# A change to a kernel

A Trainium2 kernel in Tile. Each change is traced through the code before it is run; then its result is given, and at the end why.

## The inputs

From the reference program:

~~~python
D_MODEL = 1024
BATCH = 1
SEQ = 1024
DEPTH = 1
CHUNK = 64
Q_BLOCK = 128
A_HEADS = 8
A_HEAD_DIM = 64
A_WIDTH = A_HEADS * A_HEAD_DIM
KV_LATENT = 128
IDX_HEADS = 8
IDX_DIM = 64
TOPK_MAX = 256
B_HEADS = 8
B_HEAD_DIM = 64
B_WIDTH = B_HEADS * B_HEAD_DIM
W_LORA = 64
A_LORA = 64
G_LORA = 128
D_FF = 4 * D_MODEL
RMS_EPS = 1e-6
GN_EPS = 64e-5
N_IN_A = A_WIDTH + KV_LATENT + IDX_HEADS * IDX_DIM + IDX_DIM + IDX_HEADS
N_IN_B = 3 * B_WIDTH + W_LORA + A_LORA + G_LORA
N_IN = N_IN_A + N_IN_B
MIX_WIDTH = A_WIDTH + B_WIDTH
kernel_name = 'hybrid_dsa_rwkv7_adaln_block'
_first_inputs = setup_inputs
~~~

The reference program's inputs, by name, type and shape:

~~~text
x: float32 [1, 1024, 1024]
c: float32 [1, 1024]
w_ada: float32 [1, 1024, 6144]
b_ada: float32 [1, 6144]
g_mix: float32 [1, 1024]
g_ffn: float32 [1, 1024]
w_in: float32 [1, 1024, 3016]
g_q: float32 [1, 64]
g_k: float32 [1, 64]
g_kv: float32 [1, 128]
w_uk: float32 [1, 128, 8, 64]
w_uv: float32 [1, 128, 8, 64]
mu_shift: float32 [1, 1792]
w0: float32 [1, 512]
w2: float32 [1, 64, 512]
a0: float32 [1, 512]
a2: float32 [1, 64, 512]
g2: float32 [1, 128, 512]
k_k: float32 [1, 512]
k_a: float32 [1, 512]
r_k: float32 [1, 8, 64]
ln_w: float32 [1, 512]
ln_b: float32 [1, 512]
w_out: float32 [1, 1024, 1024]
w_ff1: float32 [1, 1024, 4096]
w_ff2: float32 [1, 4096, 1024]
~~~

## The kernel

This version passes the check below. Parts that the changes do not touch are left out, as marked.

~~~python
import concourse.bass as bass
import concourse.tile as tile
from concourse import mybir
F32 = mybir.dt.float32
F32R = mybir.dt.float32r
BF16 = mybir.dt.bfloat16
I32 = mybir.dt.int32
AF = mybir.ActivationFunctionType
ALU = mybir.AluOpType
AX = mybir.AxisListType
PSUM = bass.MemoryType.PSUM
S = 1024
D = 1024
HALF = 512
FF = 4096
TOPK = 256
NEG = -1.0e30
EM05 = 0.6065306597126334
RMS_EPS = 1e-6
GN_EPS = 64e-5
LB = 1
SB = 2
UB = 4
OFF_B = 1224
C_Q, C_LAT, C_QI, C_KI = 0, 512, 640, 1152
PC = {}
_n = 0
for _name, _w in (("g_mix", 8), ("g_ffn", 8), ("b_ada", 48), ("c", 8), ("mu", 14), ("k_k", 4), ("k_a", 4),
                  ("r_k", 4), ("ln_w", 4), ("ln_b", 4), ("a0", 4), ("g_q", 1), ("g_k", 1), ("g_kv", 1)):
    PC[_name] = (_n, _w)
    _n += _w
NPC = _n
CC = {}
# ... lines 34 to 38 left out
NCC = _n
def make_consts():
    import numpy as np
    c = np.zeros((128, NCC), np.float32)
    def put(name, a):
        o, w = CC[name]
        c[:, o:o + w] = a
# ... lines 46 to 48 left out
    same = p[:, None] // 64 == p[None, :] // 64
# ... lines 50 to 70 left out
    put("cdiag", cd)
    return c
MARKS, MK = [], [None]
def body(tc, I, out, dbg=None):
    nc = tc.nc
    V, G, A, T = nc.vector, nc.gpsimd, nc.scalar, nc.tensor
    from contextlib import ExitStack
    ctx = ExitStack()
    def mmul(out, lhsT, rhs, start=True, stop=True, **kw):
        r = T.matmul(out, lhsT, rhs, start=start, stop=stop, **kw)
        if MK[0]:
            MARKS.append((MK[0], int(r.ins.name.split("-")[1])))
            MK[0] = None
        return r
    def mark(n):
        MK[0] = n
    cst = ctx.enter_context(tc.tile_pool(name="cst", bufs=1))
    per = ctx.enter_context(tc.tile_pool(name="per", bufs=1))
    wp = ctx.enter_context(tc.tile_pool(name="wp", bufs=2))
    hp = ctx.enter_context(tc.tile_pool(name="hp", bufs=1))
    dp_cm = tc.tile_pool(name="dp", bufs=1)
    dp = dp_cm.__enter__()
    pm = ctx.enter_context(tc.tile_pool(name="pm", bufs=1, space=PSUM))
    BANKS = dict(mm=2, dx=1, f=2, c=2, o=1)
    def pst(tag):
        return pm.tile([128, 512], F32, name="ps_" + tag, tag=tag, bufs=BANKS[tag])
    con = cst.tile([128, NCC], F32, name="con")
    prm = cst.tile([128, NPC], F32, name="prm")
    nc.sync.dma_start(prm, I["prm"])
    nc.sync.dma_start(con, I["con"])
    def C(name, a=0, b=None):
        o, w = CC[name]
        return con[:, o + a:o + (w if b is None else b)]
    def P(name, a=0, b=None):
        o, w = PC[name]
        return prm[:, o + a:o + (w if b is None else b)]
    ident = C("ident")
    ones128 = cst.tile([128, 128], F32, name="ones128")
    V.memset(ones128, 1.0)
    epsr = cst.tile([128, 1], F32, name="epsr")
    V.memset(epsr, RMS_EPS)
    epsg = cst.tile([128, 1], F32, name="epsg")
    V.memset(epsg, GN_EPS)
    dmat = cst.tile([128, 128], BF16, name="dmat")
    V.tensor_copy(dmat, C("dmat"))
    nsl = cst.tile([128, 8, 128], BF16, name="nsl")
    for h in range(8):
        G.tensor_scalar(nsl[:, h, :], ident, -2.0 * 2.0 ** -(h + 1), 1.0, ALU.mult, ALU.mult)
    omu = cst.tile([128, 14], F32, name="omu")
    V.tensor_scalar(omu, P("mu"), -1.0, 1.0, ALU.mult, ALU.add)
    oka = cst.tile([128, 4], F32, name="oka")
    V.tensor_scalar(oka, P("k_a"), -1.0, 1.0, ALU.mult, ALU.add)
    gqk = cst.tile([128, 1], F32, name="gqk")
    V.tensor_tensor(gqk, P("g_q"), P("g_k"), ALU.mult)
    V.tensor_scalar(gqk, gqk, 0.125, None, ALU.mult)
    w2a = cst.tile([65, 512], F32, name="w2a")
    nc.sync.dma_start(w2a[0:64], I["w2"])
    nc.sync.dma_start(w2a[64:65], I["w0"])
    a2w = cst.tile([128, 512], F32, name="a2w")
    nc.sync.dma_start(a2w[64:128], I["a2"])
    g2w = cst.tile([128, 512], F32, name="g2w")
    nc.sync.dma_start(g2w, I["g2"])
    mod = per.tile([128, 48], F32, name="mod")
    lastp = per.tile([128, 2, 14], F32, name="lastp")
    V.memset(lastp[:, 0, :], 0.0)
    Hst = [per.tile([128, 2, 64], F32, name=f"H{j}") for j in range(4)]
    for j in range(4):
        V.memset(Hst[j], 0.0)
    wn = [per.tile([128, 4, 8], F32, name=f"wn{i}") for i in range(2)]
# ... lines 140 to 142 left out
    rkvd = tc.dram_tile([12, 128, S], F32, name="rkvd")
    xwd = tc.dram_tile([128, S], F32, name="xwd")
    sgd = tc.dram_tile([128, S], F32, name="sgd")
    rnd = [tc.dram_tile([8, S], F32, name=f"rnd{i}") for i in range(3)]
    ssd = [tc.dram_tile([8, S], F32, name=f"ssd{i}") for i in range(3)]
    qid = tc.dram_tile([4, 128, S], F32, name="qid")
    kid = tc.dram_tile([64, S], F32, name="kid")
    vd = tc.dram_tile([S, 512], F32, name="vd")
    csil = cst.tile([128, 8, 32], F32, name="csil")
    V.memset(csil, 0.0)
    A.activation(csil[:, :, 0], P("c"), AF.Silu)
    g1 = per.tile([128, 16], F32, name="g1")
    def modulation(j, rp, bufs):
        mark('mod')
        pc = pst("dx")
        for nb in range(8):
            raw = rp.tile([128, 8, 128], F32, name="wraw", tag="wraw", bufs=bufs)
            col = j * 1024 + nb * 128
            nc.sync.dma_start(raw, I["w_ada"][:, col:col + 128].rearrange("(k p) n -> p k n", p=128))
            ps = pst("mm")
            for k in range(8):
                g = k % 4
                mmul(ps[32 * g:32 * g + 32, 0:128], csil[:, k, :], raw[:, k, :], start=(k < 4), stop=(k >= 4),
                     tile_position=(0, 32 * g))
            row = wp.tile([128, 128], F32, name="mrow", tag="mrow", bufs=2)
            A.copy(row, ps[:, 0:128])
            mmul(pc[:, nb:nb + 1], row, ones128[:, 0:1])
        V.tensor_tensor(mod[:, 8 * j:8 * j + 8], pc[:, 0:8], P("b_ada", 8 * j, 8 * j + 8), ALU.add)
    def mod_scale(n):
        sc = mod[:, 8:16] if n == 0 else mod[:, 32:40]
        gg = P("g_mix") if n == 0 else P("g_ffn")
        V.scalar_tensor_tensor(g1[:, 8 * n:8 * n + 8], sc, 1.0, gg, ALU.add, ALU.mult)
    def h_tiles(hp=hp):
        hh = hp.tile([128, 8, HALF], F32R, name="hh", tag="hh", bufs=1)
        hl = hp.tile([128, 8, HALF], F32R, name="hl", tag="hl", bufs=1)
        return hh, hl
    def norm_in(hf, xp, nb, tag):
        mark('norm%d' % hf)
        hh, hl = h_tiles()
        for tt in range(4):
            xin = xp.tile([128, D], F32, name="xin", tag="xin", bufs=nb)
            nc.sync.dma_start(xin, I["x"][hf * HALF + tt * 128:hf * HALF + tt * 128 + 128, :])
            jk = dp.tile([128, D], BF16, name="njk", tag="shy", bufs=2)
            ss = dp.tile([128, 2], F32, name="nss", tag="nss", bufs=2)
            A.activation(jk, xin, AF.Square, accum_out=ss[:, 0:1])
            A.activation(ss[:, 1:2], ss[:, 0:1], AF.Sqrt, scale=1.0 / D, bias=epsr)
            V.reciprocal(ss[:, 1:2], ss[:, 1:2])
            V.tensor_scalar(xin, xin, ss[:, 1:2], None, ALU.mult)
            for kk in range(2):
                ps = pst(tag)
                for k in range(4):
                    T.transpose(ps[:, k * 128:(k + 1) * 128], xin[:, (kk * 4 + k) * 128:(kk * 4 + k + 1) * 128], ident)
                v = xp.tile([128, 4, 128], F32, name="nv", tag="nv", bufs=nb)
                for k in range(4):
                    kx = kk * 4 + k
                    V.tensor_scalar(v[:, k, :], ps[:, k * 128:k * 128 + 128], g1[:, kx:kx + 1], mod[:, kx:kx + 1],
                                    ALU.mult, ALU.add)
                dst = (slice(None), slice(kk * 4, kk * 4 + 4), slice(tt * 128, tt * 128 + 128))
                A.copy(hh[dst], v)
                G.tensor_tensor(hl[dst], v, hh[dst].bitcast(F32), ALU.subtract)
        return hh, hl
    def load_xT(hf, xp):
        xT = xp.tile([128, 8, HALF], F32, name="xT", tag="xT", bufs=1)
        for tt in range(4):
            for kk in range(2):
                xin = xp.tile([128, HALF], F32, name="xin2", tag="s2", bufs=SB)
                row = hf * HALF + tt * 128
                nc.sync.dma_start(xin, I["x"][row:row + 128, kk * 512:kk * 512 + 512])
                ps = pst("dx")
                for k in range(4):
                    T.transpose(ps[:, k * 128:(k + 1) * 128], xin[:, k * 128:(k + 1) * 128], ident)
                A.copy(xT[:, kk * 4:kk * 4 + 4, tt * 128:tt * 128 + 128], ps.rearrange("p (k t) -> p k t", k=4))
        return xT
    def norm_T(xT, n, xp, hp):
        ps = pst("dx")
        for k in range(8):
            sq = xp.tile([128, HALF], F32, name="sq", tag="s2", bufs=SB)
            A.activation(sq, xT[:, k, :], AF.Square)
            g = k % 4
            mmul(ps[32 * g:32 * g + 32, :], ones128[:, 0:32], sq, start=(k < 4), stop=(k >= 4),
                 tile_position=(0, 32 * g))
        part = xp.tile([128, HALF], F32, name="part", tag="s2", bufs=SB)
        A.copy(part, ps)
        ps2 = pst("dx")
        mmul(ps2, C("sel"), part)
        rn = xp.tile([128, HALF], F32, name="rn", tag="rn", bufs=1)
        A.activation(rn, ps2, AF.Sqrt, scale=1.0 / D, bias=epsr)
        V.reciprocal(rn, rn)
        hh, hl = h_tiles(hp)
        for k in range(8):
            v = xp.tile([128, HALF], F32, name="hv", tag="s2", bufs=SB)
            V.tensor_tensor(v, xT[:, k, :], rn, ALU.mult)
            V.tensor_scalar(v, v, g1[:, 8 * n + k:8 * n + k + 1], mod[:, 24 * n + k:24 * n + k + 1], ALU.mult, ALU.add)
            A.copy(hh[:, k, :], v)
            V.tensor_tensor(hl[:, k, :], v, hh[:, k, :].bitcast(F32), ALU.subtract)
        return hh, hl
    def load_w(w, row0, nk, col0, M):
        raw = wp.tile([128, 8, 128], F32, name="wraw", tag="wraw", bufs=2)
        nc.sync.dma_start(raw[:, 0:nk, 0:M],
                          w[row0:row0 + nk * 128, col0:col0 + M].rearrange("(k p) n -> p k n", p=128))
        hi = wp.tile([128, 8, 128], F32R, name="whi", tag="whi", bufs=2)
        lo = wp.tile([128, 8, 128], F32R, name="wlo", tag="wlo", bufs=2)
        A.copy(hi[:, 0:nk, 0:M], raw[:, 0:nk, 0:M])
        G.tensor_tensor(lo[:, 0:nk, 0:M], raw[:, 0:nk, 0:M], hi[:, 0:nk, 0:M].bitcast(F32), ALU.subtract)
        return hi, lo
    def dense(w, row0, nk, col0, M, rh, rl):
        hi, lo = load_w(w, row0, nk, col0, M)
        ps = pst("mm")
        for k in range(nk):
            mmul(ps[0:M], hi[:, k, 0:M], rh(k), start=(k == 0), stop=False)
            mmul(ps[0:M], hi[:, k, 0:M], rl(k), start=False, stop=False)
            mmul(ps[0:M], lo[:, k, 0:M], rh(k), start=False, stop=(k == nk - 1))
        return ps
    def proj(hf, hT, col0, M):
        return dense(I["w_in"], 0, 8, col0, M, lambda k: hT[0][:, k, :], lambda k: hT[1][:, k, :])
    def shifted(hf, hT, mi, col0, dst=None):
        ps = proj(hf, hT, OFF_B + col0, 128)
        t1 = dp.tile([128, HALF], F32, name="sh1", tag="sh1", bufs=2)
        A.activation(t1, ps, AF.Identity, scale=omu[:, mi:mi + 1])
        y = dst if dst is not None else dp.tile([128, HALF], F32, name="shy", tag="shy", bufs=2)
        mu = P("mu", mi, mi + 1)
        V.scalar_tensor_tensor(y[:, 1:HALF], ps[:, 0:HALF - 1], mu, t1[:, 1:HALF], ALU.mult, ALU.add)
        V.scalar_tensor_tensor(y[:, 0:1], lastp[:, hf, mi:mi + 1], mu, t1[:, 0:1], ALU.mult, ALU.add)
        if hf == 0:
            A.copy(lastp[:, 1, mi:mi + 1], ps[:, HALF - 1:HALF])
        return y
    def stat(ps, src, j):
        mmul(ps[0:8, :], C("ind", 8 * j, 8 * j + 8), src, start=(j == 0), stop=(j == 3))
    def inverse(ps, i, sl, floor, scale, bias):
        st = dp.tile([8, HALF], F32, name="stt", tag="fsq", bufs=2)
        A.copy(st, ps[0:8, :])
        nc.sync.dma_start(ssd[i][:, sl], st)
        r = dp.tile([128, 32], F32, name="sti", tag="sti", bufs=2)
        nc.sync.dma_start(r, ssd[i][:, sl].rearrange("r (q n) -> r q n", n=32))
        A.activation(r, r, AF.Sqrt, scale=scale, bias=bias)
        if floor:
            V.tensor_scalar(r, r, floor, None, ALU.max)
        V.reciprocal(r, r)
        nc.sync.dma_start(rnd[i][:, sl].rearrange("r (q n) -> r q n", n=32), r)
    def spread(dst, i, j, sl):
        for h in range(2):
            nc.sync.dma_start(dst[h * 64:h * 64 + 64], rnd[i][2 * j + h:2 * j + h + 1, sl].to_broadcast([64, HALF]))
    def rwkv_proj(hf, hT):
        mark('bproj%d' % hf)
        sl = slice(hf * HALF, hf * HALF + HALF)
        pss = pst("dx")
        for i, nm in ((1, "k"), (0, "r"), (2, "v")):
            if i == 0:
                y = shifted(hf, hT, 0, 1536)
                A.activation(y[0:64], y[0:64], AF.Tanh)
                nc.sync.dma_start(xwd[:, sl], y)
                y = shifted(hf, hT, 1, 1664)
                A.activation(y, y, AF.Sigmoid)
                nc.sync.dma_start(sgd[:, sl], y)
            for j in range(4):
                y = shifted(hf, hT, 2 + i * 4 + j, i * 512 + j * 128)
                nc.sync.dma_start(rkvd[i * 4 + j, :, sl], y)
                if i == 1:
                    sq = dp.tile([128, HALF], F32, name="fsq", tag="fsq", bufs=2)
                    A.activation(sq, y, AF.Square, scale=P("k_k", j, j + 1))
                    stat(pss, sq, j)
            if i == 1:
                inverse(pss, 0, sl, 1e-12, 1.0, 0.0)
    def c3(x):
        return x.rearrange("p (c t) -> p c t", t=64)
    def flat(x):
        return x.rearrange("p a b -> p (a b)")
    def rwkv_feat(hf, j, L4, bd, gp, rp):
        mark('feat%d%d' % (hf, j))
        tw, xa, sg = L4
        sl = slice(hf * HALF, hf * HALF + HALF)
        def tmp(nm, tag=None, bufs=1):
            return rp.tile([128, HALF], F32, name=nm, tag=tag or nm, bufs=bufs)
        rT, kT = tmp("rT"), tmp("kT")
        v2 = rp.tile([128, 8, 2, 64], F32, name="v2", tag="v2", bufs=1)
# ... lines 318 to 321 left out
        KR, Lb = (gp.tile([128, 8, 2, 64], F32, name=n, tag=n, bufs=2) for n in ("KR", "Lb"))
        WC = gp.tile([128, 8], F32, name="WC", tag="WC", bufs=2)
        bvs = gp.tile([128, HALF], F32, name="bvs", tag="bvs", bufs=3)
        sig = rp.tile([128, 4, 128], F32, name="sig", tag="wincl", bufs=1)
        ps = pst("f")
# ... lines 327 to 336 left out
        A.activation(aT, pa, AF.Sigmoid, bias=P("a0", j, j + 1))
        kp = tmp("kp")
        A.activation(kp, aT, AF.Identity, scale=P("k_a", j, j + 1), bias=oka[:, j:j + 1])
# ... lines 340 to 351 left out
        A.activation(wi, pw, AF.Exp, scale=-EM05)
        A.activation(wr, pw, AF.Exp, scale=EM05)
# ... lines 354 to 362 left out
        BKs = rp.tile([128, 8, 2, 64], F32, name="BKs", tag="BKs", bufs=1)
        wcb = WC.unsqueeze(2).to_broadcast([128, 8, 64])
        G.tensor_tensor(BKs[:, :, 0, :], c3(Bh), wcb, ALU.mult)
        G.tensor_tensor(BKs[:, :, 1, :], c3(Kh), wcb, ALU.mult)
        return dict(KR=KR, Lb=Lb, WC=WC, bvs=bvs, Kh=Kh, BKs=BKs, v2=v2, **{n: t[j % len(t)] for n, t in bd.items()})
    def gram(src, KR, dst, tag):
        for u in (0, 4):
            pz = pst(tag)
            for c in range(4):
                cc = u + c
                for h in range(2):
                    r = slice(h * 64, h * 64 + 64)
                    mmul(pz[r, c * 128:c * 128 + 128], src[r, cc * 64:cc * 64 + 64], flat(KR[r, cc, :, :]),
                         tile_position=(h * 64, h * 64))
            V.tensor_tensor(dst[:, u:u + 4, :, :].rearrange("p a b c -> p a (b c)"),
                            pz.rearrange("p (a b) -> p a b", a=4),
                            C("zmask").unsqueeze(1).to_broadcast([128, 4, 128]), ALU.mult)
    def rwkv_feat2(hf, j, R, gp):
        R["Mt"] = Mt = gp.tile([128, 8, 2, 64], F32, name="Mt", tag="Mt", bufs=1)
        R["BKn"] = BKn = gp.tile([128, 8, 128], F32, name="BKn", tag="BKn", bufs=1)
        R["UV"] = UV = gp.tile([128, 8, 128], F32, name="UV", tag="UV", bufs=1)
        gram(R["Kh"], R["KR"], Mt, "c")
        for u in (0, 4):
# ... lines 386 to 388 left out
            pn3 = pn.rearrange("p (a b) -> p a b", a=4)
            A.copy(UV[64:128, u:u + 4, :], pn3[64:128])
            for h in range(2):
                r = slice(h * 64, h * 64 + 64)
                A.copy(R["Vbd"][r, u:u + 4, h, :], pn3[r, :, h * 64:h * 64 + 64])
        for u in (0, 4):
            pn = pst("c")
            for c in range(4):
                T.transpose(pn[:, c * 128:c * 128 + 128], flat(R["BKs"][:, u + c, :, :]), ident)
            A.copy(BKn[:, u:u + 4, :], pn.rearrange("p (a b) -> p a b", a=4))
    def rwkv_inv(hf, j, R, rp):
        mark('inv%d%d' % (hf, j))
        Lb, TT = R["Lb"], R["TT"]
        Ld = rp.tile([128, 8, 32], F32, name="Ld", tag="Ld", bufs=1)
        for qd in range(4):
            o = 32 * (qd % 2)
            r = slice(32 * qd, 32 * qd + 32)
            (A.copy if qd % 2 else V.tensor_copy)(Ld[r], Lb[r, :, 0, o:o + 32])
        Lu = rp.tile([128, 32, 32], F32, name="Lu", tag="Lu", bufs=1)
        V.transpose(Lu, Ld.rearrange("p u t -> p t u").unsqueeze(2).to_broadcast([128, 32, 4, 8]))
        Y = rp.tile([128, 32, 8], F32, name="Y", tag="Y", bufs=1)
        V.tensor_copy(Y.rearrange("p a b -> p (a b)"), C("yinit"))
        tmp = rp.tile([128, 128], F32, name="ytmp", tag="ytmp", bufs=1)
# ... lines 412 to 423 left out
        AT = rp.tile([128, 8, 32], F32, name="AT", tag="AT", bufs=1)
# ... lines 425 to 428 left out
        Gs = rp.tile([128, 8, 32], F32, name="Gs", tag="Gs", bufs=1)
        for u in range(8):
            for par in range(2):
                r0 = 64 * par
                mmul(pg[r0 + 32:r0 + 64, u * 32:u * 32 + 32], Lb[r0:r0 + 32, u, 0, 32:64], AT[r0:r0 + 32, u, :],
                     tile_position=(r0, r0 + 32))
        for par in range(2):
            r = slice(64 * par + 32, 64 * par + 64)
            A.copy(Gs[r].rearrange("p a b -> p (a b)"), pg[r, 0:256])
        pf = pst("c")
        for u in range(8):
            for par in range(2):
                r0 = 64 * par
                mmul(pf[r0:r0 + 32, u * 32:u * 32 + 32], Gs[r0 + 32:r0 + 64, u, :], TT[r0 + 32:r0 + 64, u, 32:64],
                     tile_position=(r0 + 32, r0))
        for par in range(2):
            r = slice(64 * par, 64 * par + 32)
            A.copy(TT[r, :, 32:64], pf[r, 0:256].rearrange("p (a b) -> p a b", b=32))
    def rwkv_chain(hf, j, R, rp):
        mark('chain%d%d' % (hf, j))
        KR, Lb, Mt, BKn, UV, Vbd, WC, TT = (R[n] for n in ("KR", "Lb", "Mt", "BKn", "UV", "Vbd", "WC", "TT"))
        H, Xb, Ub = Hst[j], R["Xb"], R["Ub"]
        On = rp.tile([128, 4, 2, 64], F32, name="On", tag="On", bufs=2)
        for c in range(8):
            px, pu, ph = pst("o"), pst("c"), pst("c")
            mmul(px[:, 0:128], flat(Mt[:, c, :, :]), flat(Vbd[:, c, :, :]), start=True, stop=False,
                 skip_group_check=True)
            mmul(px[:, 0:128], flat(KR[:, c, :, :]), flat(H), start=False, stop=False, skip_group_check=True)
            for h in range(2):
                V.tensor_copy(Xb[h * 64:h * 64 + 64, h, :], px[0:64, h * 64:h * 64 + 64])
            mmul(pu[0:64, 0:128], TT[:, c, :], flat(Xb))
            V.tensor_copy(UV[0:64, c, :], pu[0:64, 0:128])
            for h in range(2):
                A.copy(Ub[h * 64:h * 64 + 64, h, :], pu[0:64, h * 64:h * 64 + 64])
            mmul(ph[:, 0:128], BKn[:, c, :], UV[:, c, :])
            mmul(px[64:128, 0:128], Lb[:, c, 1, :], flat(Ub), start=False, stop=True, tile_position=(0, 64),
                 skip_group_check=True)
            for h in range(2):
                r = slice(h * 64, h * 64 + 64)
                V.scalar_tensor_tensor(H[r, h, :], H[r, h, :], WC[r, c:c + 1], ph[r, h * 64:h * 64 + 64],
                                       ALU.mult, ALU.add)
            p = (c % 2) * 64
            A.copy(On[p:p + 64, c // 2, :, :].rearrange("p b c -> p (b c)"), px[64:128, 0:128])
        return On
    def rwkv_out(hf, j, R, On, sg, rp):
        mark('rout%d%d' % (hf, j))
        O16 = On.rearrange("p a c d -> p (a c) d")
        st = rp.tile([128, 2, 8], F32, name="gst", tag="gst", bufs=2)
        V.tensor_reduce(st[:, 0, :], O16, AX.X, ALU.add)
        V.tensor_scalar(st[:, 0, :], st[:, 0, :], 1.0 / 64, None, ALU.mult)
        V.tensor_tensor(O16, O16, st[:, 0, :].unsqueeze(2).to_broadcast([128, 8, 64]), ALU.subtract)
        sq = rp.tile([128, 8, 64], F32, name="gsq", tag="gsq", bufs=1)
        A.activation(sq, O16, AF.Square)
        V.tensor_reduce(st[:, 1, :], sq, AX.X, ALU.add)
        A.activation(st[:, 1, :], st[:, 1, :], AF.Sqrt, scale=1.0 / 64, bias=epsg)
        V.reciprocal(st[:, 1, :], st[:, 1, :])
# ... lines 485 to 488 left out
        ob = rp.tile([128, HALF], F32, name="ob", tag="gsq", bufs=1)
        A.activation(ob, pn, AF.Identity, scale=P("ln_w", j, j + 1), bias=P("ln_b", j, j + 1))
# ... lines 491 to 495 left out
    def attn_proj(hf, hT):
# ... lines 497 to 499 left out
        def t2(nm, tag, bufs=2):
            return dp.tile([128, HALF], F32, name=nm, tag=tag, bufs=bufs)
        def stats(x, j, pss):
            s2 = t2("asq", "fsq")
            A.activation(s2, x, AF.Square)
            stat(pss, s2, j)
        def rescale(i, pss, gcol, dst):
            inverse(pss, i, sl, None, 1.0 / 64, epsr)
            for j in range(4):
                y = t2("ary", "shy")
                nc.sync.dma_start(y, dst(j))
                pb = t2("arb", "sh1")
                spread(pb, i, j, sl)
                if gcol is None:
                    V.tensor_tensor(y, y, pb, ALU.mult)
                else:
                    V.scalar_tensor_tensor(y, y, gcol, pb, ALU.mult, ALU.mult)
                nc.sync.dma_start(dst(j), y)
        ps = proj(hf, hT, C_KI, 72)
# ... lines 519 to 530 left out
        ps = proj(hf, hT, C_LAT, 128)
# ... lines 532 to 535 left out
        pc = pst("dx")
        mmul(pc, ones128, sq)
        rn = t2("arn", "arn", 1)
        A.activation(rn, pc, AF.Sqrt, scale=1.0 / 128, bias=epsr)
# ... lines 540 to 542 left out
        wkv = wp.tile([128, 2, 512], F32, name="wkv", tag="wraw", bufs=2)
# ... lines 544 to 546 left out
        for j in range(4):
            pk = pst("mm")
            mmul(pk, wkv[:, 0, j * 128:j * 128 + 128], cT)
            kr = t2("kr0", "shy")
            A.copy(kr, pk)
            stats(kr, j, pss)
            nc.sync.dma_start(khd[j, :, sl], kr)
        for tt in range(4):
            pv = pst("mm")
            mmul(pv, cT[:, tt * 128:tt * 128 + 128], wkv[:, 1, :])
            vs = t2("vs", "sh1")
            A.copy(vs, pv)
            nc.sync.dma_start(vd[t0 + tt * 128:t0 + tt * 128 + 128, :], vs)
        rescale(1, pss, None, lambda j: khd[j, :, sl])
        pss = pst("dx")
        for j in range(4):
            ps = proj(hf, hT, C_Q + j * 128, 128)
            qr = t2("qr0", "shy")
            A.copy(qr, ps)
            stats(qr, j, pss)
            nc.sync.dma_start(qhd[hf, j], qr)
        rescale(2, pss, gqk, lambda j: qhd[hf, j])
    def indexer(hf, ap, mp):
        mark('idx%d' % hf)
        def width(b):
            return (4 * hf + b + 1) * 128
        masks = []
        for b in range(4):
            mk = mp.tile([128, width(b)], BF16, name=f"mk{b}", tag=f"mk{b}", bufs=1)
            masks.append(mk)
        blocks = [b for b in range(4) if 4 * hf + b >= 2]
        for b in range(4):
            if b not in blocks:
                W = width(b)
                if W > 128:
                    V.memset(masks[b][:, 0:W - 128], 0.0)
                V.tensor_copy(masks[b][:, W - 128:W], C("cdiag"))
        nb = len(blocks)
        sc = {}
        SW = (hf + 1) * HALF
        kir = ap.tile([128, S], F32, name="kir", tag="kir", bufs=1)
        for r in (0, 64):
            nc.sync.dma_start(kir[r:r + 64, 0:SW], kid[:, 0:SW])
        kiH = ap.tile([128, S], F32R, name="kiH", tag="kiH", bufs=1)
        kiL = ap.tile([64, S], F32R, name="kiL", tag="kiL", bufs=1)
        A.copy(kiH[:, 0:SW], kir[:, 0:SW])
        V.tensor_tensor(kiL[:, 0:SW], kir[0:64, 0:SW], kiH[0:64, 0:SW].bitcast(F32), ALU.subtract)
        for b in blocks:
            s_ = ap.tile([128, width(b)], F32, name=f"sc{b}", tag=f"sc{b}", bufs=1)
            sc[b] = s_
        for h in range(8):
            qr = ap.tile([64, HALF], F32, name="iqr", tag="iqr", bufs=2)
            nc.sync.dma_start(qr, qid[h // 2, (h % 2) * 64:(h % 2) * 64 + 64, hf * HALF:hf * HALF + HALF])
            qs = ap.tile([128, HALF], F32R, name="iqs", tag="iqs", bufs=2)
            A.copy(qs[0:64], qr)
            V.tensor_tensor(qs[64:128], qr, qs[0:64].bitcast(F32), ALU.subtract)
            for b in blocks:
                W = width(b)
                s_ = sc[b]
                for c0 in range(0, W, 512):
                    n = min(512, W - c0)
                    ps = pst("f")
                    tq = slice(b * 128, b * 128 + 128)
                    mmul(ps[:, 0:n], qs[:, tq], kiH[:, c0:c0 + n], start=True, stop=False)
                    mmul(ps[:, 0:n], qs[0:64, tq], kiL[:, c0:c0 + n], start=False, stop=True)
                    rl = ap.tile([128, 512], F32, name="rl", tag="rl", bufs=3)
                    A.activation(rl[:, 0:n], ps[:, 0:n], AF.Relu)
                    if h == 0:
                        V.tensor_scalar(s_[:, c0:c0 + n], rl[:, 0:n], wn[hf][:, b, 0:1], None, ALU.mult)
                    else:
                        V.scalar_tensor_tensor(s_[:, c0:c0 + n], rl[:, 0:n], wn[hf][:, b, h:h + 1],
                                               s_[:, c0:c0 + n], ALU.mult, ALU.add)
        for b in blocks:
            V.memset(sc[b][0:64, width(b) - 64:width(b)], -3.0e38)
        vb = [b for i, b in enumerate(blocks) if i in (0, 3)]
        ab = [b for b in blocks if b not in vb]
        nv, na = len(vb), len(ab)
        jk = ap.tile([128, S], BF16, name="jk", tag="jk", bufs=1)
        jka = ap.tile([128, S], BF16, name="jka", tag="jka", bufs=1)
        def small(nm, n, dt=F32):
            return ap.tile([128, n], dt, name=nm, tag=nm, bufs=1)
        top = {}
        for b in vb:
            tp = ap.tile([128, width(b)], BF16, name=f"top{b}", tag=f"top{b}", bufs=1)
# ... lines 631 to 638 left out
        for bit in range(31, -1, -1):
# ... lines 640 to 645 left out
            for i, b in enumerate(vb):
                src = top[b] if bit >= 16 else sc[b]
                thr = 0.0 if bit == 31 else cand.bitcast(F32)[:, i:i + 1]
                V.tensor_scalar(jk[:, 0:width(b)], src, thr, 0.0, ALU.is_ge, ALU.add, accum_out=cv[:, i:i + 1])
            for i, b in enumerate(ab):
                if bit == 31:
# ... lines 652 to 664 left out
        for i, b in enumerate(ab):
            V.tensor_scalar(jk[:, 0:width(b)], sc[b], canda.bitcast(F32)[:, i:i + 1], 0.0, ALU.is_gt, ALU.add,
                            accum_out=ca[:, i:i + 1])
        up, lo16, cy = small("up", na), small("lo16", na, I32), small("cy", na)
        V.tensor_scalar(up, ca, TOPK - 0.5, None, ALU.is_ge)
        V.tensor_scalar(lo16, prea, 65535, None, ALU.bitwise_and)
        V.tensor_tensor(lo16, lo16, up, ALU.add)
        V.tensor_scalar(cy, lo16, 65535.5, None, ALU.is_ge)
        V.tensor_scalar(lo16, lo16, 65535, None, ALU.bitwise_and)
        V.tensor_scalar(prea, prea, 16, None, ALU.logical_shift_right)
        V.tensor_tensor(prea, prea, cy, ALU.add)
        V.tensor_scalar(prea, prea, 16, None, ALU.logical_shift_left)
        V.tensor_tensor(prea, prea, lo16, ALU.bitwise_or)
        V.tensor_tensor(canda, prea, xma, ALU.bitwise_xor)
        need = small("need", nb)
        zer = ap.tile([128, S], BF16, name="zer", tag="zer", bufs=1)
        V.memset(zer, 0.0)
        for i, b in enumerate(blocks):
            W = width(b)
# ... lines 684 to 686 left out
            gt = jk[:, 0:W]
            V.tensor_scalar(gt, sc[b], th, 0.0, ALU.is_gt, ALU.add, accum_out=need[:, i:i + 1])
            V.tensor_scalar(need[:, i:i + 1], need[:, i:i + 1], -1.0, float(TOPK), ALU.mult, ALU.add)
            eq = ap.tile([128, S], BF16, name="eq", tag="eq", bufs=1)
            V.tensor_scalar(eq[:, 0:W], sc[b], th, None, ALU.is_equal)
            V.tensor_tensor_scan(sc[b], eq[:, 0:W], zer[:, 0:W], 0.0, ALU.add, ALU.add)
            V.scalar_tensor_tensor(eq[:, 0:W], sc[b], need[:, i:i + 1], eq[:, 0:W], ALU.is_le, ALU.mult)
            V.tensor_tensor(gt, gt, eq[:, 0:W], ALU.add)
            V.tensor_scalar(masks[b], gt, -1.0, -NEG, ALU.add, ALU.mult)
        return masks
    def attention(hf, masks, ap):
        mark('attn%d' % hf)
        SW = (hf + 1) * HALF
        klo = [ap.tile([65, S], F32R, name=f"klo{h}", tag=f"klo{h}", bufs=1) for h in range(2)]
        qlo = [ap.tile([65, HALF], F32R, name=f"q2{h}", tag=f"q2{h}", bufs=1) for h in range(2)]
        for h in range(2):
            G.dma_start(klo[h][64:65, :], I["spos"])
        for j in range(4):
            vj = ap.tile([128, 8, 128], F32, name="vj", tag="vj", bufs=1)
# ... lines 706 to 708 left out
            for h in range(2):
                hr = slice(h * 64, h * 64 + 64)
                kr = ap.tile([128, S], F32, name="kr", tag="kr", bufs=1)
                nc.sync.dma_start(kr[0:64, 0:SW], khd[j, hr, 0:SW])
                nc.sync.dma_start(kr[64:128, 0:SW], khd[j, hr, 0:SW])
                k1 = ap.tile([128, S], F32R, name=f"kh{h}", tag=f"kh{h}", bufs=1)
                A.copy(k1[:, 0:SW], kr[:, 0:SW])
                V.tensor_tensor(klo[h][0:64, 0:SW], kr[0:64, 0:SW], k1[0:64, 0:SW].bitcast(F32), ALU.subtract)
                kh.append(k1)
                qr = ap.tile([64, HALF], F32, name="qr", tag="qr", bufs=2)
                nc.sync.dma_start(qr, qhd[hf, j, hr, :])
                q1 = ap.tile([128, HALF], F32R, name=f"qs{h}", tag=f"qs{h}", bufs=1)
                A.copy(q1[0:64], qr)
                V.tensor_tensor(q1[64:128], qr, q1[0:64].bitcast(F32), ALU.subtract)
                V.tensor_copy(qlo[h][0:64], q1[0:64].bitcast(F32))
                V.tensor_scalar(qlo[h][64:65], ones128[64:65, 0:1].to_broadcast([1, HALF]), 2.0 ** -(2 * j + h + 1),
                                None, ALU.mult)
                qs.append(q1)
            po = pst("o")
            for b in range(4):
                i = 4 * hf + b
                W = (i + 1) * 128
                tq = slice(b * 128, b * 128 + 128)
                PT = []
                for h in range(2):
                    hd = 2 * j + h
                    L = ap.tile([128, S], F32, name="L", tag="L", bufs=2)
                    m2 = ap.tile([128, 4], F32, name="m2", tag="m2", bufs=4)
                    npc = (W + 511) // 512
                    for pc in range(npc):
                        c0 = pc * 512
                        n = min(512, W - c0)
                        ps = pst("f")
                        last = pc == npc - 1
                        mmul(ps[:, 0:n], qs[h][:, tq], kh[h][:, c0:c0 + n], start=True, stop=False)
                        mmul(ps[:, 0:n], qlo[h][:, tq], klo[h][:, c0:c0 + n], start=False, stop=not last)
                        if last:
                            mmul(ps[:, n - 128:n], nsl[:, hd, :], dmat, start=False, stop=True)
                        V.tensor_tensor_reduce(L[:, c0:c0 + n], ps[:, 0:n], masks[b][:, c0:c0 + n], 1.0, -3e38,
                                               ALU.add, ALU.max, m2[:, pc:pc + 1])
                    if npc == 2:
                        V.tensor_scalar(m2[:, 2:3], m2[:, 0:1], m2[:, 1:2], -1.0, ALU.max, ALU.mult)
# ... lines 751 to 755 left out
                    pT = ap.tile([128, S], F32, name=f"PT{h}", tag=f"PT{h}", bufs=1)
                    for pc in range(npc):
                        c0 = pc * 512
                        n = min(512, W - c0)
                        px = pst("c")
                        for s in range(n // 128):
                            T.transpose(px[:, s * 128:s * 128 + 128], L[:, c0 + s * 128:c0 + s * 128 + 128], ident)
                        (A.copy if (pc + h) % 2 else V.tensor_copy)(pT[:, c0:c0 + n], px[:, 0:n])
                    PT.append(pT)
                for s in range(i + 1):
                    for h in range(2):
                        mmul(po[h * 64:h * 64 + 64, tq], vj[:, s, h * 64:h * 64 + 64], PT[h][:, s * 128:s * 128 + 128],
                             start=(s == 0), stop=(s == i), tile_position=(0, h * 64), skip_group_check=True)
            oa = ap.tile([128, HALF], F32, name="oa", tag="oa", bufs=2)
            A.copy(oa, po)
            nc.sync.dma_start(mixd[j, :, hf * HALF:hf * HALF + HALF], oa)
    def out_proj(hf, xp, hp):
        mark('oproj%d' % hf)
        xT = load_xT(hf, xp)
        mh = hp.tile([128, 8, HALF], F32R, name="hh", tag="hh", bufs=1)
        ml = hp.tile([128, 8, HALF], F32R, name="hl", tag="hl", bufs=1)
        for k in range(8):
            v = xp.tile([128, HALF], F32, name="hv", tag="s2", bufs=SB)
            nc.sync.dma_start(v, mixd[k, :, hf * HALF:hf * HALF + HALF])
            A.copy(mh[:, k, :], v)
            V.tensor_tensor(ml[:, k, :], v, mh[:, k, :].bitcast(F32), ALU.subtract)
        for d in range(8):
            ps = dense(I["w_out"], 0, 8, d * 128, 128, lambda k: mh[:, k, :], lambda k: ml[:, k, :])
            V.scalar_tensor_tensor(xT[:, d, :], ps, mod[:, 16 + d:17 + d], xT[:, d, :], ALU.mult, ALU.add)
        return xT
    def ffn(hf, xT, hT, fp, xp, hook=None):
        mark('ffn%d' % hf)
        GF = 4
        for fg in range(FF // 128 // GF):
            if hook and fg == 6:
                hook()
                mark('ffn%d' % hf)
            uh, ul = [], []
            for f in range(GF):
                ps = dense(I["w_ff1"], 0, 8, (fg * GF + f) * 128, 128,
                           lambda k: hT[0][:, k, :], lambda k: hT[1][:, k, :])
                r = fp.tile([128, HALF], F32, name="ur", tag="s2", bufs=SB)
                A.activation(r, ps, AF.Relu)
                a = fp.tile([128, HALF], F32R, name="uh", tag="uh", bufs=UB)
                b = fp.tile([128, HALF], F32R, name="ul", tag="ul", bufs=UB)
                A.activation(a, r, AF.Square)
                V.tensor_tensor(r, r, r, ALU.mult)
                V.tensor_tensor(b, r, a.bitcast(F32), ALU.subtract)
                uh.append(a)
                ul.append(b)
            for d in range(8):
                ps = dense(I["w_ff2"], fg * GF * 128, GF, d * 128, 128, lambda k: uh[k], lambda k: ul[k])
                V.scalar_tensor_tensor(xT[:, d, :], ps, mod[:, 40 + d:41 + d], xT[:, d, :], ALU.mult, ALU.add)
        for tt in range(4):
            for kk in range(2):
                o = xp.tile([128, HALF], F32, name="xout", tag="s2", bufs=SB)
                ps = pst("f" if hf else "dx")
                for k in range(4):
                    T.transpose(ps[:, k * 128:k * 128 + 128], xT[:, kk * 4 + k, tt * 128:tt * 128 + 128], ident)
                (A.copy if kk else V.tensor_copy)(o, ps)
                row = hf * HALF + tt * 128
                nc.sync.dma_start(out[0, row:row + 128, kk * 512:kk * 512 + 512], o)
    with tc.tile_pool(name="m0", bufs=1, reuse_waits="tile") as xp:
        modulation(1, xp, 12)
        modulation(0, xp, 12)
        mod_scale(0)
    with tc.tile_pool(name="nx", bufs=1, reuse_waits="tile") as xp:
        hT0 = norm_in(0, xp, 2, "f")
    dpc = [hT0, None]
    def rwkv(hf):
        with tc.tile_pool(name=f"rg{hf}", bufs=1, reuse_waits="tile") as gp:
            with tc.tile_pool(name=f"rf{hf}", bufs=1, reuse_waits="tile") as rp:
                sl = slice(hf * HALF, hf * HALF + HALF)
                tw = rp.tile([65, HALF], F32, name="tw", tag="tw")
                xa = rp.tile([128, HALF], F32, name="xa", tag="xa")
                sg = rp.tile([128, HALF], F32, name="sg", tag="sg")
                G.memset(tw[64:65], 1.0)
                nc.sync.dma_start(tw[0:64], xwd[0:64, sl])
                nc.sync.dma_start(xa[64:128], xwd[64:128, sl])
                nc.sync.dma_start(sg, sgd[:, sl])
                bd = dict(Vbd=[gp.tile([128, 8, 2, 64], F32, name="Vbd")],
                          TT=[gp.tile([128, 8, 64], F32, name=f"TT{i}") for i in range(2)],
                          Xb=[gp.tile([128, 2, 64], F32, name=f"Xb{i}") for i in range(2)],
                          Ub=[gp.tile([128, 2, 64], F32, name=f"Ub{i}") for i in range(2)])
                for ts in bd.values():
                    for t in ts:
                        G.memset(t, 0.0)
                L4 = (tw, xa, sg)
                R, On = {}, {}
                R[0] = rwkv_feat(hf, 0, L4, bd, gp, rp)
                rwkv_inv(hf, 0, R[0], rp)
                R[1] = rwkv_feat(hf, 1, L4, bd, gp, rp)
                for j in range(4):
                    rwkv_feat2(hf, j, R[j], gp)
                    On[j] = rwkv_chain(hf, j, R[j], rp)
                    if j > 0:
                        rwkv_out(hf, j - 1, R[j - 1], On[j - 1], sg, rp)
                    if j < 3:
                        rwkv_inv(hf, j + 1, R[j + 1], rp)
                    if j < 2:
                        R[j + 2] = rwkv_feat(hf, j + 2, L4, bd, gp, rp)
                rwkv_out(hf, 3, R[3], On[3], sg, rp)
    def attn(hf):
        with tc.tile_pool(name=f"mk{hf}", bufs=1, reuse_waits="tile") as mp:
            with tc.tile_pool(name=f"ix{hf}", bufs=1, reuse_waits="tile") as ap:
                masks = indexer(hf, ap, mp)
            with tc.tile_pool(name=f"at{hf}", bufs=1, reuse_waits="tile") as ap:
                attention(hf, masks, ap)
    rwkv_proj(0, hT0)
    rwkv(0)
    attn_proj(0, hT0)
    for j in range(2, 6):
        modulation(j, wp, 2)
    mod_scale(1)
    hT1 = norm_in(1, dp, 1, "dx")
    attn(0)
    rwkv_proj(1, hT1)
    attn_proj(1, hT1)
    dp_cm.__exit__(None, None, None)
    with tc.tile_pool(name="ff0", bufs=1, reuse_waits="tile") as fp:
        rwkv(1)
        attn(1)
        with tc.tile_pool(name="ff1", bufs=1, reuse_waits="tile") as fq:
            st = []
            def second():
                xT = out_proj(1, fq, fq)
                st.extend([xT, norm_T(xT, 1, fq, fq)])
            xT = out_proj(0, fp, hp)
            ffn(0, xT, norm_T(xT, 1, fp, hp), fp, fp, second)
            ffn(1, st[0], st[1], fp, fq)
    ctx.close()
def _layout(inp):
    import numpy as np
    def cols(a):
        a = np.asarray(a, np.float32).reshape(-1)
        return a.reshape(-1, 128).T
    mu = np.asarray(inp["mu_shift"]).reshape(-1)
    order = np.concatenate([mu[1536:1664], mu[1664:1792], mu[0:1536]])
    parts = dict(g_mix=cols(inp["g_mix"]), g_ffn=cols(inp["g_ffn"]), b_ada=cols(inp["b_ada"]), c=cols(inp["c"]),
                 mu=cols(order), k_k=cols(inp["k_k"]), k_a=cols(inp["k_a"]), r_k=cols(inp["r_k"]),
                 ln_w=cols(inp["ln_w"]), ln_b=cols(inp["ln_b"]), a0=cols(inp["a0"]),
                 g_q=np.tile(np.asarray(inp["g_q"]).reshape(-1, 1), (2, 1)),
                 g_k=np.tile(np.asarray(inp["g_k"]).reshape(-1, 1), (2, 1)),
                 g_kv=np.asarray(inp["g_kv"]).reshape(-1, 1))
    prm = np.zeros((128, NPC), np.float32)
    for n, a in parts.items():
        o, w = PC[n]
        prm[:, o:o + w] = a
    arr = dict(x=np.asarray(inp["x"])[0], w_ada=np.asarray(inp["w_ada"])[0], w_in=np.asarray(inp["w_in"])[0],
               w_out=np.asarray(inp["w_out"])[0], w_ff1=np.asarray(inp["w_ff1"])[0],
               w_ff2=np.asarray(inp["w_ff2"])[0], w2=np.asarray(inp["w2"])[0], w0=np.asarray(inp["w0"]).reshape(1, 512),
               a2=np.asarray(inp["a2"])[0], g2=np.asarray(inp["g2"])[0],
               w_uk=np.asarray(inp["w_uk"])[0].reshape(128, 512), w_uv=np.asarray(inp["w_uv"])[0].reshape(128, 512),
               prm=prm, con=make_consts(), spos=np.arange(S, dtype=np.float32).reshape(1, S))
    return {k: np.ascontiguousarray(v) for k, v in arr.items()}
def kernel(**inputs):
    import concourse.bacc as _bacc
    import concourse.tile as _tile
    from concourse.bass_utils import run_bass_kernel_spmd as _run
    nc = _bacc.Bacc("TRN2", target_bir_lowering=False, num_devices=1)
    arr = _layout(inputs)
    arrays, I = {}, {}
    for n, a in arr.items():
        arrays[f"in_{n}_dram"] = a
        I[n] = nc.dram_tensor(f"in_{n}_dram", a.shape, mybir.dt.from_np(a.dtype), kind="ExternalInput").ap()
    out = nc.dram_tensor("out_0_dram", (1, S, D), F32, kind="ExternalOutput").ap()
    with _tile.TileContext(nc) as tc:
        body(tc, I, out)
    r = _run(nc, [arrays], core_ids=[0])
    return r.results[0]["out_0_dram"]
~~~

## The check

Each version is built for the chip and then run in the instruction-level simulator with its race detector on. The run must end, and the outputs must be finite and agree with the reference within bounds. A version can fail by a data race, a semaphore race, a deadlock, NaN or inf, wrong values, a read of memory that it has not written, or a refusal by the build. The simulator fills memory that was never written with NaN and refuses most reads of bytes that still belong to an earlier tile. Tile gives a tile its slot at its first write; tiles of one tag take their slots in the order in which the code first writes them, while other ready work may be reordered; a deadlock over slots is found when the kernel is built.

## Change 1, to the kernel above

~~~diff
--- before.py
+++ after.py
@@ -152,22 +152,23 @@
     V.memset(csil, 0.0)
     A.activation(csil[:, :, 0], P("c"), AF.Silu)
     g1 = per.tile([128, 16], F32, name="g1")
-    def modulation(j, rp, bufs):
+    def modulation(j, nb, pool, bufs, tag):
         mark('mod')
-        pc = pst("dx")
-        for nb in range(8):
-            raw = rp.tile([128, 8, 128], F32, name="wraw", tag="wraw", bufs=bufs)
-            col = j * 1024 + nb * 128
-            nc.sync.dma_start(raw, I["w_ada"][:, col:col + 128].rearrange("(k p) n -> p k n", p=128))
-            ps = pst("mm")
-            for k in range(8):
-                g = k % 4
-                mmul(ps[32 * g:32 * g + 32, 0:128], csil[:, k, :], raw[:, k, :], start=(k < 4), stop=(k >= 4),
-                     tile_position=(0, 32 * g))
-            row = wp.tile([128, 128], F32, name="mrow", tag="mrow", bufs=2)
-            A.copy(row, ps[:, 0:128])
-            mmul(pc[:, nb:nb + 1], row, ones128[:, 0:1])
-        V.tensor_tensor(mod[:, 8 * j:8 * j + 8], pc[:, 0:8], P("b_ada", 8 * j, 8 * j + 8), ALU.add)
+        raw = pool.tile([128, 8, 128], F32, name="wraw", tag="wraw", bufs=bufs)
+        col = j * 1024 + nb * 128
+        nc.sync.dma_start(raw, I["w_ada"][:, col:col + 128].rearrange("(k p) n -> p k n", p=128))
+        ps = pst(tag)
+        for k in range(8):
+            g = k % 4
+            mmul(ps[32 * g:32 * g + 32, 0:128], csil[:, k, :], raw[:, k, :], start=(k < 4), stop=(k >= 4),
+                 tile_position=(0, 32 * g))
+        row = wp.tile([128, 128], F32, name="mrow", tag="mrow", bufs=2)
+        A.copy(row, ps[:, 0:128])
+        mmul(ps[:, 128:129], row, ones128[:, 0:1])
+        m = 8 * j + nb
+        V.tensor_tensor(mod[:, m:m + 1], ps[:, 128:129], P("b_ada", m, m + 1), ALU.add)
+    fill = [False]
+    later = [(j, nb) for j in range(2, 6) for nb in range(8)]
     def mod_scale(n):
         sc = mod[:, 8:16] if n == 0 else mod[:, 32:40]
         gg = P("g_mix") if n == 0 else P("g_ffn")
@@ -254,6 +255,8 @@
             mmul(ps[0:M], lo[:, k, 0:M], rh(k), start=False, stop=(k == nk - 1))
         return ps
     def proj(hf, hT, col0, M):
+        if later and fill[0]:
+            modulation(*later.pop(0), wp, 2, "mm")
         return dense(I["w_in"], 0, 8, col0, M, lambda k: hT[0][:, k, :], lambda k: hT[1][:, k, :])
     def shifted(hf, hT, mi, col0, dst=None):
         ps = proj(hf, hT, OFF_B + col0, 128)
@@ -769,26 +772,27 @@
             oa = ap.tile([128, HALF], F32, name="oa", tag="oa", bufs=2)
             A.copy(oa, po)
             nc.sync.dma_start(mixd[j, :, hf * HALF:hf * HALF + HALF], oa)
-    def out_proj(hf, xp, hp):
+    def load_mixed(hf, xp, hp):
         mark('oproj%d' % hf)
         xT = load_xT(hf, xp)
-        mh = hp.tile([128, 8, HALF], F32R, name="hh", tag="hh", bufs=1)
-        ml = hp.tile([128, 8, HALF], F32R, name="hl", tag="hl", bufs=1)
+        mh, ml = h_tiles(hp)
         for k in range(8):
             v = xp.tile([128, HALF], F32, name="hv", tag="s2", bufs=SB)
             nc.sync.dma_start(v, mixd[k, :, hf * HALF:hf * HALF + HALF])
             A.copy(mh[:, k, :], v)
             V.tensor_tensor(ml[:, k, :], v, mh[:, k, :].bitcast(F32), ALU.subtract)
+        return xT, mh, ml
+    def out_proj(hf, xT, mh, ml):
+        mark('oproj%d' % hf)
         for d in range(8):
             ps = dense(I["w_out"], 0, 8, d * 128, 128, lambda k: mh[:, k, :], lambda k: ml[:, k, :])
             V.scalar_tensor_tensor(xT[:, d, :], ps, mod[:, 16 + d:17 + d], xT[:, d, :], ALU.mult, ALU.add)
-        return xT
-    def ffn(hf, xT, hT, fp, xp, hook=None):
+    def ffn(hf, xT, hT, fp, xp, hooks={}):
         mark('ffn%d' % hf)
         GF = 4
         for fg in range(FF // 128 // GF):
-            if hook and fg == 6:
-                hook()
+            if fg in hooks:
+                hooks[fg]()
                 mark('ffn%d' % hf)
             uh, ul = [], []
             for f in range(GF):
@@ -816,8 +820,9 @@
                 row = hf * HALF + tt * 128
                 nc.sync.dma_start(out[0, row:row + 128, kk * 512:kk * 512 + 512], o)
     with tc.tile_pool(name="m0", bufs=1, reuse_waits="tile") as xp:
-        modulation(1, xp, 12)
-        modulation(0, xp, 12)
+        for j in (1, 0):
+            for nb in range(8):
+                modulation(j, nb, xp, 12, "mm")
         mod_scale(0)
     with tc.tile_pool(name="nx", bufs=1, reuse_waits="tile") as xp:
         hT0 = norm_in(0, xp, 2, "f")
@@ -863,26 +868,30 @@
                 attention(hf, masks, ap)
     rwkv_proj(0, hT0)
     rwkv(0)
+    fill[0] = True
     attn_proj(0, hT0)
-    for j in range(2, 6):
-        modulation(j, wp, 2)
-    mod_scale(1)
     hT1 = norm_in(1, dp, 1, "dx")
     attn(0)
     rwkv_proj(1, hT1)
     attn_proj(1, hT1)
+    assert not later
+    mod_scale(1)
     dp_cm.__exit__(None, None, None)
     with tc.tile_pool(name="ff0", bufs=1, reuse_waits="tile") as fp:
         rwkv(1)
         attn(1)
         with tc.tile_pool(name="ff1", bufs=1, reuse_waits="tile") as fq:
             st = []
-            def second():
-                xT = out_proj(1, fq, fq)
-                st.extend([xT, norm_T(xT, 1, fq, fq)])
-            xT = out_proj(0, fp, hp)
-            ffn(0, xT, norm_T(xT, 1, fp, hp), fp, fp, second)
-            ffn(1, st[0], st[1], fp, fq)
+            def load1():
+                st.append(load_mixed(1, fq, fq))
+            def proj1():
+                out_proj(1, *st[0])
+            def norm1():
+                st.append(norm_T(st[0][0], 1, fq, fq))
+            L0 = load_mixed(0, fp, hp)
+            out_proj(0, *L0)
+            ffn(0, L0[0], norm_T(L0[0], 1, fp, hp), fp, fp, {4: load1, 6: proj1, 7: norm1})
+            ffn(1, st[0][0], st[1], fp, fq)
     ctx.close()
 def _layout(inp):
     import numpy as np
~~~

### Trace

1. The diff, hunk by hunk.
- `modulation` now does one 128-column block: `raw` from a passed pool, one PSUM bank of the passed tag, product in columns 0:128, column sum in 128:129 of that bank, and one column of `mod`. `fill` and `later` (32 pairs) are new.
- `proj` may pop one pair and call `modulation(..., wp, 2, "mm")` before its `dense`.
- `out_proj` splits into `load_mixed` (xT, mh, ml) and the product. `h_tiles(hp)` replaces two tile calls.
- `ffn` takes a dict of hooks.
- Prologue: 16 calls for j = 1, 0 in pool `m0`, tag `mm`.
- Main sequence: `fill[0] = True` after `rwkv(0)`, the loop over j = 2..5 removed, `assert not later`, `mod_scale(1)` moved, hooks at 4, 6 and 7.

2. Arguments and names. `modulation(*later.pop(0), wp, 2, "mm")` binds j, nb, pool, bufs, tag. `later` and `fill` are assigned before any `proj` call. The body-level loop variables `j` and `nb` are not free variables of the printed helpers: `norm_in` has `nb` as a parameter and `indexer` assigns its own. This closes.

3. Does `mmul(ps[:, 128:129], row, ones128[:, 0:1])`, with start=True, damage the product in the same bank? For k = 0..3, groups start in quadrants 0..3 at columns 0:128; for k = 4..7 they accumulate and stop. The Trainium skill's PSUM page states that `first_mm` clears written-bits over the bank and the quadrants written, but not data. Quadrant 1's start at k = 1 leaves quadrant 0's bits alone, so k = 4 still adds. The last start covers all four quadrants, but all four groups have stopped and nothing accumulates in 0:128 again. It also needs `row`, which `A.copy(row, ps[:, 0:128])` writes, so ScalarE's read of the bank precedes it by a data dependency that Tile tracks.

4. Is column 128 written on every partition that VectorE reads? `row` is [128,128], so M = 128 and the output is [128,1]. `row` is filled from all four quadrants, each written with 32 rows by `csil[:, k, :]`, zero except in column 0. The column sum is therefore the sum of the eight partial products, as before. The add has one PSUM input and one SBUF input, fp32, legal for VectorE. Indices: (0,0) gives m = 0, (3,5) gives m = 29, (5,7) gives m = 47; `raw` columns start at 0, 3712 and 6016, so the last block ends at 6144, exactly 48 × 128.

5. Slots of `mm` (2 banks). Call n takes a bank, call n+1 the other, call n+2 waits for call n's VectorE add. That add waits only for the column sum, which waits for `row`. `mrow` has 2 slots, freed by the column-sum matmul. No tile is needed by something behind its own slot wait. In `proj`, the modulation bank is first written before `dense` writes its own, and its final reader is traced before `dense`. No cycle is formed even with the outstanding bank of a previous `shifted`: its readers are `A.activation`, one `V.scalar_tensor_tensor` and, for `hf == 0`, the `lastp` copy, all traced earlier.

6. Could `dx` (1 bank) deadlock while `pss` is open across `proj`? In `rwkv_proj(1)`, `pss = pst("dx")` is first written at the first `stat` and stays live until `inverse`. Old `modulation` used `dx` for `pc`; calling that there would have blocked. The new one passes `"mm"` and never touches `dx`, so the interleaving in `rwkv_proj(1)` and around `stats` is clean.

7. Slots of `wraw` in `wp` (2). First filled `proj`: modulation raw, then `load_w` raw, alternating. `wkv` shares the tag and is read in the `pk` and `pv` loops; those printed loops contain no `proj`. The C_Q loop's first modulation raw follows them. Shape [128,8,128] is 4 KiB, equal to [128,2,512]; no growth. `mrow` already existed in `wp`. The `m0` pool keeps 12 × 4 KiB.

8. Does `later` run empty before the assert? Filled calls printed: `attn_proj(0)` has C_KI, C_LAT and four C_Q, 6; `rwkv_proj(1)` has 12 + 2 = 14; `attn_proj(1)` has 6. Total 26, short of 32. This must be resolved. Lines 519 to 530 and others in `attn_proj` are left out. `qid` is [4,128,S], read by `indexer` as `qid[h // 2, ...]` for both halves, with no printed writer; `C_QI` spans 512 columns (640 to 1152), i.e. four 128-column projections, with no printed use. The omitted part of `attn_proj` must produce these, and `proj` is the helper whose outputs go that way. With four per half: 10 + 14 + 10 = 34, two more than 32. The last pop falls in `attn_proj(1)` at its eighth call; the two after it find an empty list, and `if later and` skips. The assert holds on that count; the lines themselves are unseen.

9. Who reads `mod` columns 16..47 before they exist? `norm_in(1)` reads 0..7 and `g1` 0..7, both from the prologue. `mod_scale(1)` reads 32:40 after the assert. `out_proj` reads 16..23, `norm_T` with n = 1 reads 24..31, `ffn` reads 40..47: all traced after. `g1[:, 8:16]` is read only in `norm_T`. Every reader has its writer earlier in the trace.

10. `load_mixed` and `h_tiles`. Default `hp` is overridden by the passed pool; names, tags, dtype and bufs equal the removed lines. For half 0: hh/hl in `hp` written, read by `out_proj(0)`, then `norm_T` reallocates the tags. Tuple `L0` keeps Python references to mh and ml; does this hold their slots? Releases depend on accessors, and no accessor of mh follows `out_proj(0)`. The statement order evaluates `norm_T(L0[0], ...)` after `out_proj(0, *L0)`.

11. Hooks. `FF // 128 // GF` = 8, so fg runs 0..7 and keys 4, 6, 7 all fire. At 4, `load1` writes xT, hh, hl, s2 in `fq`, and `dx` through transposes copied out at once; `norm_T(0)`'s `dx` tiles are finished in trace order. `mixd` for half 1 was written by `rwkv(1)` and `attn(1)`, traced before; it is a Tile-tracked DRAM tile as far as visible. At 6, `out_proj(1, *st[0])` gets xT, mh, ml. At 7, `norm_T` fills new hh/hl in `fq` after mh's last read. `st` is then [(xT, mh, ml), (hh, hl)], matching `ffn(1, st[0][0], st[1], fp, fq)`. Live `uh`/`ul` tiles at a hook: those of group fg−1, whose readers are all traced. `fq` holds the same tags and sizes as before, only longer, inside its same `with`.

12. Removed waits: with the j loop gone, nothing relied on it except data through `mod`; Tile rederives those edges. `hT0`'s slots are still last read by `attn_proj(0)` before `norm_in(1)` rewrites them.

13. Weighing. The riskiest new access is the column-sum matmul in the product's own bank; it is closed by the read `A.copy(row, ps[:, 0:128])` that feeds it, and by start clearing bits rather than data. The remaining uncertainty is the count in step 8, where 34 calls against 32 blocks is strongly implied but not printed. The forecast is a pass.

Verdict before the run: it passes the check (chance of passing: 90 in 100).

### Result

The version passed the check.

## Why change 1 passed

A near version deadlocked:

~~~text
DeadlockException: Deadlock detected!
Tile xin_3365 (needed by I-3366, InstDMACopy from kernel.py::185) is waiting for a slot of tag 'xin' (without tag= or offset=, a tile's tag is its name) of pool 'dp' (bufs=1); all of that tag's slots are held by xin_3333.
Tile wraw_3206 (needed by I-3207, InstDMACopy from kernel.py::242) is waiting for a slot of tag 'wraw' (without tag= or offset=, a tile's tag is its name) of pool 'wp' (bufs=2); all of that tag's slots are held by wraw_3139, wraw_3191.
Tile ps_dx_3141 (needed by I-3142, InstMatmult from kernel.py::80) is waiting for a slot of tag 'dx' of pool 'pm' (bufs=1); all of that tag's slots are held by ps_dx_3086.
[cut]
~~~

From that version to this one:

~~~diff
--- before.py
+++ after.py
@@ -257,5 +257,5 @@
     def proj(hf, hT, col0, M):
         if later and fill[0]:
-            modulation(*later.pop(0), wp, 2, "dx")
+            modulation(*later.pop(0), wp, 2, "mm")
         return dense(I["w_in"], 0, 8, col0, M, lambda k: hT[0][:, k, :], lambda k: hT[1][:, k, :])
     def shifted(hf, hT, mi, col0, dst=None):
~~~

The place most likely to break was the PSUM tag of the interleaved `modulation`. `proj` is called while `pss = pst("dx")` is open: in the `C_Q` loop, `stats(qr, j, pss)` writes it first after the first projection, and `rescale` reads it only after the fourth. `BANKS` gives `dx=1`, so a call that needs `dx` from the second projection on waits for `pss`, while `pss` waits for later projections. `modulation(*later.pop(0), wp, 2, "mm")` takes an `mm` bank instead. Its last reader, the VectorE add, is traced before `dense` takes one, so no cycle forms.

The near version differs only in `"dx"`. Its message has ps_dx_3141 waiting on ps_dx_3086. wraw_3139 and wraw_3191 are both held and wraw_3206 waits, so the later `load_w` cannot start. The ids 3139 and 3191 lie 52 apart, and 3087 lies 52 before 3139, directly after 3086. This likely makes ps_dx_3086 the `pss` of the `C_Q` loop in `attn_proj(0, hT0)` and ps_dx_3141 the second projection's modulation bank. The rule comes from the code and the message: a tile that waits for a one-slot tag inside another's open accumulation deadlocks when the rest of that accumulation needs a slot that the waiting work holds, here one of `wraw`.

On a chip. No chip run of this version is shown, and a pass in the simulator leaves that open.

The trace in hindsight. The forecast was right. Step 6 decided it: it saw that `pss` holds the only `dx` bank across `proj`, and that `"mm"` avoids it. It worked this out for `rwkv_proj(1)` and extended it to `stats`; the near version likely stuck earlier, in `attn_proj(0)`. The recount gives 10 + 14 + 10 = 34 filled calls against 32 blocks. Step 8 rested on left-out lines of `attn_proj` for eight of those calls; the pass settles that `assert not later` holds, though not the exact count. The sharing of one bank in step 3 is backed by the PSUM page of the Trainium skill, since a start clears bits and not data.

To carry over. When work that takes a PSUM bank is moved into a helper called inside a loop, list which tags hold an accumulation open across each call and compare them with the bank counts. A one-bank tag that is already open there deadlocks if closing it depends on the blocked work, as here through the two `wraw` slots that the later `load_w` needs.
